# A change to a kernel

A Trainium2 kernel in raw Bass. Each change is traced through the code before it is run; then its result is given, and at the end why.

## The inputs

From the reference program:

~~~python
D_MODEL = 1024
BATCH = 1
SEQ = 512
DEPTH = 2
DEEPNORM_ALPHA = (2 * DEPTH) ** 0.25
DEEPNORM_BETA = (8 * DEPTH) ** -0.25
LN_EPS = 1e-5
ROPE_THETA = 500000.0
ROPE_FRACTION = 4
RWKV_HEAD_DIM = 64
RWKV_DIM = D_MODEL // 2
RWKV_HEADS = RWKV_DIM // RWKV_HEAD_DIM
DECAY_LORA = max(32, int(round(1.8 * D_MODEL ** 0.5 / 32)) * 32)
ICLR_LORA = max(32, int(round(1.8 * D_MODEL ** 0.5 / 32)) * 32)
GATE_LORA = max(32, int(round(0.6 * D_MODEL ** 0.8 / 32)) * 32)
RWKV_GN_EPS = 64e-5
RWKV_PROJ_COLS = 3 * RWKV_DIM + DECAY_LORA + ICLR_LORA + GATE_LORA
MOBA_HEAD_DIM = 128
MOBA_WIDTH = D_MODEL - RWKV_DIM
MOBA_HEADS = MOBA_WIDTH // MOBA_HEAD_DIM
MOBA_BLOCK = 256
MOBA_TOPK = 3
MOBA_Q_CHUNK = 16
AB_IN_COLS = RWKV_PROJ_COLS + 3 * MOBA_WIDTH
AB_OUT_COLS = RWKV_DIM + MOBA_WIDTH
DIL_PAIRS = ((128, 1), (512, 4), (2048, 16))
DIL_GROUPS = len(DIL_PAIRS)
DIL_HEAD_DIM = 128
DIL_HEADS = D_MODEL // DIL_HEAD_DIM
C_WIDTH = DIL_HEADS * DIL_HEAD_DIM
def setup_inputs(seed=0):
    out = dict(first_inputs(seed))
    for name, value in second_inputs(seed + 1).items():
        if name != "x":
            out[name + "_2"] = value
    return out
def setup_inputs(seed=0):
    import zlib
    import numpy as np
    out = dict(_drawn_inputs(seed))
    spreads = {}
    factors = {'ab_w_up': 8.0,
     'ab_a0': 6.435,
     'ab_k_k': 156.455,
     'ab_k_a': 8.0,
     'ab_lnx_g': 8.0,
     'ab_lnx_b': 8.0,
     's5_lambda_re_2': 200.0,
     'mix_gain_2': 3.59,
     'ln_mix_post_2': 3.131,
     'ln_ffn_pre_2': 3.376,
     'ln_ffn_post_2': 48.163,
     's5_lambda_im_2': 24.221,
     's5_b_re_2': 33.704,
     's5_b_im_2': 34.184,
     's5_c_re_2': 34.68,
     's5_c_im_2': 33.864,
     's5_log_dt_2': 24.345}
    for name, (base, spread) in spreads.items():
        noise = np.random.default_rng([zlib.crc32(name.encode()), seed]).standard_normal(out[name].shape)
        drawn = base * np.exp(spread * noise) if base else spread * noise
        out[name] = jnp.asarray(drawn.astype(out[name].dtype))
    for name, factor in factors.items():
        out[name] = (out[name] * factor).astype(out[name].dtype)
    return out
~~~

## The kernel

This version passes the check below. Parts that the changes do not touch are left out, as marked.

~~~python
from collections import namedtuple
from contextlib import ExitStack
import numpy as np
import concourse.bass as bass
from concourse import mybir
F32 = mybir.dt.float32
F32R = mybir.dt.float32r
BF16 = mybir.dt.bfloat16
ALU = mybir.AluOpType
ACT = mybir.ActivationFunctionType
AX = mybir.AxisListType
P = 128
T = 512
D = 1024
# ... lines 15 to 19 left out
NEG = -1e30
C = 64
NCH = T // C
NT = T // P
# ... lines 24 to 28 left out
GEMM_BANKS = (0, 1, 2, 3, 7)
SHIFT_BANK, MEAN_BANK, SQUARE_BANK = 4, 5, 6
# ... lines 31 to 35 left out
    at, out = 0, {}
# ... lines 37 to 52 left out
TILE = 4 * T
# ... lines 54 to 56 left out
MAP_AT, MAP_N = offsets(MAP_COLS)
MAP_BASE = 16512
at_of = lambda name: MAP_BASE + MAP_AT[name][0]
# ... lines 60 to 62 left out
LINE_AT = lambda i: at_of("lines") + i * TILE
INV2, SS2, INV, SQ0, SQ1, SUM, SSUM, DELTA = range(8)
# ... lines 65 to 70 left out
    inv = np.float32(500000.0) ** (-np.arange(16, dtype=np.float32) / np.float32(16))
# ... lines 72 to 88 left out
    return np.concatenate([a[k] for k in CONST_COLS], 1)
def mask_array():
    q, k = np.arange(P)[:, None], np.arange(P)[None]
    bias = lambda ok: np.where(ok, 0.0, NEG)
    i, j = q % 32, k % 32
    q4 = 4 * i + q // 32
    parts = {"identb": np.eye(P), "causal": bias(k <= q), "prev": bias(k >= q), "causal4": bias(k <= q4), "prev4": bias(k >= q4),
             "mod4": bias(j <= i)[:, 0:32], "mod16": bias(((i - j) % 4 == 0) & ((k < 96) | (j <= i))), "spare": np.zeros((P, 608))}
    return np.concatenate([parts[n] for n in MASK_COLS], 1).astype(np.float32)
class Core:
    def __init__(self, nc, io, ctx):
        self.nc, self.io = nc, io
        COUNTS.clear()
        sem = lambda n: ctx.enter_context(nc.semaphore(n))
        place = lambda n, shape, at, d=F32: nc.alloc_sbuf_tensor_at(n, shape, d, offset=at)
# ... lines 104 to 107 left out
        self.Y = place("Y", [P, KD, T], at_of("Y"))
        self.line = [place(f"line{i}", [P, T], LINE_AT(i)) for i in range(8)]
# ... lines 110 to 112 left out
        at, size = at_of("W"), KT * P * 4
        self.w_hi = [place(f"w_hi{i}", [P, KT * P], at + 2 * i * size, F32R) for i in range(SLOTS)]
        self.w_lo = [place(f"w_lo{i}", [P, KT * P], at + (2 * i + 1) * size, F32R) for i in range(SLOTS)]
        self.source = [place(n, [P, KD, T], at_of("S") + i * KD * TILE, F32R) for i, n in enumerate(("xh", "xl"))]
# ... lines 117 to 119 left out
        self.psum = [self.banks[:, i, :] for i in range(8)]
# ... lines 121 to 132 left out
    def const(self, name, rows=slice(None)):
        a, b = CONST_AT[name]
        return self.consts[rows, a:b]
# ... lines 136 to 138 left out
    def param(self, name, j=None):
        a, b = PARAM_AT[name]
        return self.params[:, a:b] if j is None else self.params[:, a + j:a + j + 1]
# ... lines 142 to 152 left out
    def wait_left(self, eng, i):
        eng.wait_ge(self.freed(i), self.turn_of[i] + 1)
# ... lines 155 to 158 left out
    def __init__(self, core, name, at=None, end=None):
        core.stage += 1
        self.core, self.nc, self.tag = core, core.nc, f"{name}{core.stage}_"
        self.ctx = ExitStack()
        self.own, self.cleared = [], []
        self.at, self.end = at_of("S") if at is None else at, end_of("W") if end is None else end
# ... lines 165 to 171 left out
    def sb(self, name, shape, dt=F32):
        n = 4
        for d in shape[1:]:
            n *= d
        at, self.at = self.at, self.at + (n + 31) // 32 * 32
        assert self.at <= self.end, (self.tag, name, self.at - self.end)
        return self.nc.alloc_sbuf_tensor_at(self.tag + name, shape, dt, offset=at)
    def placed(self, name, shape, at, dt=F32):
        return self.nc.alloc_sbuf_tensor_at(self.tag + name, shape, dt, offset=at)
    def sems(self, names, prefix=""):
        made = [self.nc.alloc_semaphore(self.tag + prefix + n) for n in names.split()]
        self.own += made
        return namedtuple("Semaphores", names)(*made)
    def block(self, pool=None):
        block = self.ctx.enter_context(self.nc.Block(no_gpsimd_drain=True))
        self.cleared, self.core.to_clear = self.core.to_clear, []
# ... lines 188 to 204 left out
def inv_root(act, out, src, sem, bias=0.0, scale=1.0):
    done(act, act.activation(out, src, ACT.Ln, bias=bias, scale=scale), sem)
    done(act, act.activation(out, out, ACT.Exp, scale=-0.5), sem)
# ... lines 208 to 213 left out
    def act(self, act, core, b, i):
        pass
    def dve(self, dve, core, b, i):
        pass
class Plain(Evac):
    def __init__(self, Z, off=0):
        self.Z, self.off = Z, off
    def act(self, act, core, b, i):
        act.activation(self.Z[:, b + self.off, :], core.bank(i), ACT.Copy).then_inc(core.freed(i), 1)
class Scaled(Evac):
    def __init__(self, Z, off, rms, scale=1.0):
        self.Z, self.off, self.rms, self.scale = Z, off, rms, scale
    def dve(self, dve, core, b, i):
        dve.wait_ge(self.rms.late.inv, 2)
        dve.scalar_tensor_tensor(self.Z[:, b + self.off, :], core.bank(i), self.scale, core.line[INV2][:],
                                 ALU.mult, ALU.mult).then_inc(core.freed(i), 1)
class Residual(Evac):
    def __init__(self, Y, X):
        self.Y, self.X = Y, X
    def dve(self, dve, core, b, i):
        dve.scalar_tensor_tensor(self.Y[:, b, :], self.X[:, b, :], ALPHA, core.bank(i), ALU.mult, ALU.add).then_inc(core.freed(i), 1)
# ... lines 235 to 237 left out
    def __init__(self, Y):
        self.Y = Y
    def dve(self, dve, core, b, i):
        dve.tensor_tensor(self.Y[:, b, :], self.Y[:, b, :], core.bank(i), ALU.add).then_inc(core.freed(i), 1)
# ... lines 242 to 244 left out
    def __init__(self, hh, hl, n, before=None):
        self.hh, self.hl, self.before = hh, hl, before
        self.off = before.off + n if before else 0
    def setup(self, st, tag):
        line = st.core.line
# ... lines 250 to 271 left out
    def __init__(self, hh, hl, rms):
        self.hh, self.hl, self.rms = hh, hl, rms
    def setup(self, st, tag):
        line = st.core.line
        self.gate, self.up, self.prod, self.sg = (line[i] for i in (SQ0, SQ1, SUM, SSUM))
# ... lines 277 to 287 left out
        inv = core.line[INV2][:]
# ... lines 289 to 306 left out
    def __init__(self, Z, at, params_in):
        self.Z, self.at, self.params_in = Z, at, params_in
    def setup(self, st, tag):
        pitch = 4 * (T + 8)
        self.tmp = [st.placed(f"{tag}tmp{i}", [P, T + 1], self.at + i * pitch) for i in range(2)]
# ... lines 312 to 316 left out
    def act(self, act, core, b, i):
        if b >= 2:
            act.wait_ge(self.s.mixed, b - 1)
        act.activation(self.tmp[b % 2][:, 1:T + 1], core.bank(i), ACT.Copy).then_inc(core.freed(i), 1)
    def dve(self, dve, core, b, i):
        tmp, diff = self.tmp[b % 2], self.diff[b % 2]
# ... lines 323 to 333 left out
    def __init__(self, Z, off, scale=1.0, before=None, n=0):
        self.Z, self.off, self.scale, self.before, self.n = Z, off, scale, before, n
    def setup(self, st, tag):
        line = st.core.line
        self.sw, self.sn, self.cs = (line[i][0:32, :] for i in (SUM, SSUM, DELTA))
        self.s = st.sems("swapped turned roped", tag)
    def act(self, act, core, b, i):
        act.activation(self.Z[:, b + self.off, :], core.bank(i), ACT.Copy, scale=self.scale).then_inc(core.freed(i), 1)
# ... lines 342 to 358 left out
    def __init__(self, core, st, tag):
        self.core = core
        s = st.sems("sq summed total inv", tag + "late_")
        self.sq, self.summed, self.total, self.inv = s
    def square(self, act, k):
        core = self.core
# ... lines 365 to 368 left out
        line = self.core.line
# ... lines 370 to 375 left out
        core = self.core
        pe.wait_ge(self.summed, KD - 1)
        pe.matmul(core.psum[MEAN_BANK], core.const("mean"), core.line[SS2][:], start=True, stop=True).then_inc(self.total, 1)
    def act(self, act):
        core = self.core
        act.wait_ge(self.total, 1)
        inv_root(act, core.line[INV2][:], core.psum[MEAN_BANK], self.inv, core.param("eps_rms"))
class LayerNorm:
    shifts = True
    def __init__(self, core, st, tag, gain, bias, parts, rms=False, spill=None):
        self.core, self.gain, self.bias, self.spill = core, gain, bias, spill
        self.xh, self.xl = parts
        self.s = st.sems("shift centred pre sq sum ssum delta e2 kept var inv less less_pool scaled src_hi x src_lo", tag + "ln_")
        self.src_hi, self.src_lo = self.s.src_hi, self.s.src_lo
        self.late = Late(core, st, tag) if rms else None
    def setup(self, b0):
        self.b0 = b0
# ... lines 393 to 398 left out
        core = self.core
# ... lines 400 to 402 left out
        core, s = self.core, self.s
        delta, e2, mean = core.psum[MEAN_BANK], core.psum[SQUARE_BANK], core.const("mean")
# ... lines 405 to 413 left out
        core, s, Y = self.core, self.s, self.core.Y
# ... lines 415 to 428 left out
        core, s = self.core, self.s
# ... lines 430 to 437 left out
        core, s, Y, line = self.core, self.s, self.core.Y, self.core.line
# ... lines 439 to 453 left out
        core, s, line = self.core, self.s, self.core.line
# ... lines 455 to 471 left out
        core, s, Y, line = self.core, self.s, self.core.Y, self.core.line
# ... lines 473 to 504 left out
    def __init__(self, core, st, tag, post, parts=None, pre=None, restored=None):
        self.core, self.post, self.pre, self.restored = core, post, pre, restored
# ... lines 507 to 512 left out
        self.b0 = b0
    def pe_tail(self, pe):
        core, s = self.core, self.s
# ... lines 516 to 523 left out
        core, s = self.core, self.s
# ... lines 525 to 531 left out
        core, s, line = self.core, self.s, self.core.line
# ... lines 533 to 544 left out
        core, s, line = self.core, self.s, self.core.line
# ... lines 546 to 553 left out
        core, s, X, Y, line = self.core, self.s, self.core.X, self.core.Y, self.core.line
# ... lines 555 to 585 left out
    def __init__(self, st, src, parts, landed=None):
        self.src, self.landed = src, landed
        self.xh, self.xl = parts
        s = st.sems("src_hi src_lo", "split_")
        self.src_hi, self.src_lo = s
# ... lines 591 to 597 left out
class Hidden:
    late = None
    def __init__(self, parts, lo=None, before=0):
        self.xh, self.xl = parts
        self.src_lo, self.before = lo, before
    def high(self, act, k):
        pass
    def low(self, dve, k):
        pass
class Product:
    def __init__(self, core, st, tag, n_blocks, kts, segments, source, norm=None, beside=(), ring=GEMM_BANKS, ahead=()):
        self.core, self.source, self.norm, self.beside = core, source, norm, beside
        self.ahead = ahead
        self.kts, self.U = kts, len(kts)
        self.u0, self.b0 = core.n_units, core.n_blocks
        self.n_blocks, self.n = n_blocks, n_blocks * self.U
# ... lines 614 to 626 left out
    def __init__(self, core, st, parts, aside=None, split_before=False, split_on=False):
        self.core, self.parts, self.aside = core, parts, aside
        self.u0, self.end = parts[0].u0, parts[-1].u0 + parts[-1].n
        self.n_head = 0 if split_before else SLOTS
        self.splits = self.end + SLOTS if split_on else self.end
# ... lines 632 to 634 left out
        core = self.core
# ... lines 636 to 640 left out
        core, upto = self.core, min(self.splits + RAW, len(self.core.stream))
# ... lines 642 to 806 left out
def attention(core, name, heads, kinds, bias=None, end=None):
    nc = core.nc
    G = len(kinds)
    H = len(heads)
    K = heads[0]["k"].shape[0]
# ... lines 812 to 994 left out
        def pool(gp):
            for i in range(2):
                gp.memset(diag[i][:], 0.0).then_inc(s.zeroed, 1)
# ... lines 998 to 1287 left out
    def __init__(self, core, st, x):
        self.core, self.x = core, x
        self.l, self.cum = core.line[SUM], core.line[SSUM]
        self.parts = st.placed("gate_parts", [P, T], LINE_AT(DELTA), BF16)
        self.mid = st.placed("gate_mid", [P, T], LINE_AT(DELTA) + 2 * T, BF16)
        self.s = st.sems("biased log zeroed row split low", "gate_")
# ... lines 1294 to 1340 left out
class Forget:
# ... lines 1342 to 1385 left out
    def mix(self, pe, i):
        core, s = self.core, self.s
        h, qb = self.items[i]
        rows = HALF_ROWS[h % 2]
# ... lines 1390 to 1409 left out
    def act(self, act, j):
# ... lines 1411 to 1428 left out
        if 1 <= i <= 16:
            h, qb = self.items[i - 1]
            rows = HALF_ROWS[h % 2]
            act.wait_ge(s.mixed, i)
            act.activation(self.v[rows, h // 2, qb * P:(qb + 1) * P], core.psum[7][rows, 0:P], ACT.Copy).then_inc(s.mixed_out, 1)
    def dve(self, dve, j):
        pass
# ... lines 1436 to 1442 left out
    def normalise(self, dve, j):
        s = self.s
        i = self.item(j)
        if 0 <= i < 16:
            n = (self.items[i][1] + 1) * P
            dve.wait_ge(s.expd, i + 1)
# ... lines 1449 to 1458 stand in the diff
    def middle(self, pe, j):
        self.forget.middle(pe, j)
# ... lines 1461 to 1486 stand in the diff
        if i:
# ... lines 1488 to 1496 stand in the diff
        ident = core.const("ident")
        if step == "begin":
            ml = slice(32, 36)
            for c in range(2):
                for b in range(NT):
                    mm = pe.transpose(core.psum[3 + c][:, b * P:(b + 1) * P], Y[:, 6 + c, b * P:(b + 1) * P], ident)
                mm.then_inc(s.vt, 1)
            for b in range(NT):
                mm = pe.matmul(core.psum[5][:, 4 * b:4 * b + 4], self.source[:, b * P:(b + 1) * P], ident[ml, 32:36], start=True, stop=True)
            mm.then_inc(s.vt, 1)
# ... lines 1507 to 1518 stand in the diff
                self.score(pe, i + 1)
            else:
                pe.wait_ge(s.weight, i + 1)
# ... lines 1522 to 1580 stand in the diff
        elif isinstance(step, int):
            i = step
            h, j = self.items[i]
            n = T - j * P
            dve.wait_ge(s.weight, i + 1)
            if i >= 2:
                dve.wait_ge(s.heads_sum, i - 1)
            dve.tensor_tensor(self.PT[:, i % 2, 0:n], self.E[:, i % 2, 0:n], core.psum[3 + i % 2][:, 0:n], ALU.mult).then_inc(s.weight_done, 1)
# ... lines 1589 to 1641 stand in the diff
            for c in range(2):
                act.wait_ge(s.tok, 3 + c)
                act.activation(self.tokK[:, c], core.psum[2].rearrange("p (n t) -> p n t", t=C), ACT.Copy).then_inc(s.tok_out, 1)
        elif step == "out":
            act.wait_ge(s.o_ready, 1)
            for c in range(2):
                act.activation(core.Y[:, 2 + c, :], core.psum[c], ACT.Copy).then_inc(s.o_out, 1)
# ... lines 1649 to 1656 stand in the diff
    def gather(self, dve, i):
        core, s = self.core, self.s
        m = 6 if i == 0 else i - 1
        mask = core.const("lmask")[:, m * C:(m + 1) * C].rearrange("p (o t) -> p o t", o=1).broadcast_to([P, 2 * NCH, C])
        bank = core.banks[:, 0:2, :].rearrange("p c (n t) -> p (c n) t", t=C)
        to = (self.part if i else self.S)[:].rearrange("p c n t -> p (c n) t")
        dve.wait_ge(s.pairs, i + 1)
        if i > 1:
            dve.wait_ge(s.summed, i - 1)
        dve.tensor_tensor(to, bank, mask, ALU.mult).then_inc(s.masked, 1)
        if i:
# ... lines 1668 to 1682 stand in the diff
            dve.tensor_copy(self.elast[:], chunks(qe[:])[:, :, :, C - 1]).then_inc(s.last, 1)
            dve.wait_ge(s.last, 1)
            dve.memset(self.elast[:, :, 0:1], 0.0).then_inc(s.last, 1)
            dve.wait_ge(s.last, 2)
            for c in range(2):
                decay = self.elast[:, c, 0:NCH - 1].rearrange("p (o n) -> p o n", o=1).broadcast_to([P, C, NCH - 1])
                dve.tensor_copy(self.spread[:, c].rearrange("p (v n) -> p v n", v=C), decay).then_inc(s.decay0, 1)
            dve.tensor_tensor(qe[:], qe[:], self.q, ALU.mult).then_inc(s.qe_done, 1)
            dve.wait_ge(s.k, 1)
            dve.wait_ge(s.eke, 1)
# ... lines 1693 to 1707 left out
    def pairs(self, pe, lhs, rhs):
        for c in range(2):
            for n in range(NCH):
                cols = slice(n * C, (n + 1) * C)
                for half in HALF_ROWS:
                    mm = pe.matmul(self.core.psum[c][half, cols], lhs[half, c, cols], rhs[half, c, cols], start=True, stop=True)
        mm.then_inc(self.s.pairs, 1)
    def tok(self, pe, bank, src, c):
        ident = self.core.const("ident")
        for n in range(NCH):
            for half in HALF_ROWS:
                mm = pe.matmul(self.core.psum[bank][half, n * C:(n + 1) * C], src[half, c, n * C:(n + 1) * C], ident[half, half], start=True, stop=True)
# ... lines 1720 to 1726 stand in the diff
            pe.wait_ge(s.tok_out, 2)
            pe.wait_ge(s.k, 1)
            self.pairs(pe, self.kk, self.q)
            pe.wait_ge(s.ke_done, 1)
# ... lines 1731 to 1742 left out
        elif step == "out":
# ... lines 1744 to 1747 left out
            for c in range(2):
                for n in range(NCH):
                    cols = slice(n * C, (n + 1) * C)
# ... lines 1751 to 1760 left out
class HeadTiles(Evac):
    def __init__(self, ring, heads):
        self.ring, self.heads = ring, heads
# ... lines 1764 to 1784 left out
    def dve(self, dve, core, b, i):
# ... lines 1786 to 1788 left out
        n, rows = 4 * h + r, slice(0, 32)
# ... lines 1790 to 1800 left out
class Dilated:
# ... lines 1802 to 1804 left out
    def __init__(self, core, st, ring, parts):
# ... lines 1806 to 1945 left out
    def __init__(self, core, st, at):
        self.core = core
        self.A, self.th, self.sq = ([st.placed(f"{n}{j}", [P, T], at + (2 * i + j) * TILE) for j in range(2)]
                                    for i, n in enumerate(("A", "th", "s5sq")))
        self.inv, self.wglu = st.placed("s5inv", [P, T], at + 6 * TILE), st.placed("wglu", [P, 512], at + 7 * TILE)
        self.s = st.sems("wglu_in square poly tanh_in tanhed halved gelu glu sigm glued sq total inv normed", "s5_")
# ... lines 1952 to 2016 left out
class HeadNorms:
    ORDER = (4, 5, 2, 3, 6, 7)
    GATES = {2: 4, 3: 5, 6: 14, 7: 15}
    def __init__(self, core, st, Z, hgrn, mlstm):
        self.core, self.Z, self.hgrn, self.mlstm = core, Z, hgrn, mlstm
        self.sq, self.inv = core.line[INV2], core.line[SS2]
        spare = st.placed("sig7", [P, T], at_of("consts") + 4 * CONST_AT["ropec"][0])
        self.sig = {2: core.line[SQ0], 3: core.line[SQ1], 6: core.line[SUM], 7: spare}
        self.s = st.sems("sig squared total log inv normed gated silu", "norm_")
    def act(self, act, step):
        core, s = self.core, self.s
        if step == "sig":
            for i, g in self.GATES.items():
                act.activation(self.sig[i][:], self.Z[:, g, :], ACT.Sigmoid).then_inc(s.sig, 1)
            return
        i = self.ORDER.index(step)
# ... lines 2033 to 2039 stand in the diff
        act.wait_ge(s.total, i + 1)
        if i:
            act.wait_ge(s.normed, i)
        act.activation(self.inv[:], core.psum[2], ACT.Ln, bias=core.param("eps_rms"), scale=1.0 / 64).then_inc(s.log, 1)
        act.wait_ge(s.log, i + 1)
        act.activation(self.inv[:], self.inv[:], ACT.Exp, scale=-0.5).then_inc(s.inv, 1)
# ... lines 2046 to 2056 left out
    def dve(self, dve, step):
# ... lines 2058 to 2063 left out
        dve.scalar_tensor_tensor(y, y, core.param("gain", step), self.inv[:], ALU.mult, ALU.mult).then_inc(s.normed, 1)
        if step in self.GATES:
            n = i - 1
            dve.wait_ge(s.sig, list(self.GATES).index(step) + 1)
            dve.wait_ge(s.normed, i + 1)
            dve.tensor_tensor(y, y, self.sig[step][:], ALU.mult).then_inc(s.gated, 1)
# ... lines 2070 to 2088 stand in the diff
        @block.scalar
        def _(act):
            for part, step in order:
# ... lines 2092 to 2246 left out
    def act(self, act, j):
        pass
# ... lines 2249 to 2294 left out
def load_and_project(core, Z):
    with Stage(core, "load") as st:
# ... lines 2297 to 2301 left out
        scale = P ** -0.5
# ... lines 2303 to 2318 left out
def up(core, st, tag, parts, source, h, before=None):
    n = h[0].shape[1]
    e = SquaredRelu(*h, n, before)
    parts.append(Product(core, st, f"up{tag}_", n, (KD,), [(n, e)], source))
    return e
def down(core, st, tag, parts, h, first, made=None, norm=None):
    n = h[0].shape[1]
    out = Residual(core.Y, core.X) if first else Accumulate(core.Y)
    source = Hidden(h, made.s.hidden_lo, made.off) if made else Hidden(h)
    parts.append(Product(core, st, f"down{tag}_", KD, (KD,) * (n // KD), [(KD, out)], source, norm))
def first_layers(core, O):
    with Stage(core, "first") as st:
# ... lines 2331 to 2333 left out
        made = up(core, st, 0, parts, ln1, h)
# ... lines 2335 to 2337 left out
def dilated_layer(core):
    with Stage(core, "dil") as st:
        x, h = core.source, core.hidden[PIECE[0]]
        ln2 = LayerNorm(core, st, "b", "ln2g0", "ln2b0", x)
# ... lines 2342 to 2352 left out
        h = core.hidden[PIECE[1]]
        made = up(core, st, "a", parts, ln1, h)
        down(core, st, "a", parts, h, True, made)
        def pool(gp):
# ... lines 2357 to 2363 stand in the diff
        sn, cs = st.placed("sin", [P, 8, T], at), st.placed("cos", [P, 8, T], at + 8 * TILE)
        Cc = st.placed("s5c", [P, 2, 8, 32], at_of("consts") + 4 * CONST_AT["ropec"][0] + 4608)
        BT = st.placed("s5b", [P, 2, 2, P], at_of("masks") + 2 * MASK_AT["causal4"][0])
# ... lines 2367 to 2389 stand in the diff
        x, h = core.source, core.hidden[FT]
        s = st.sems("restored stored_sp stored_act")
        mixed = RmsPost(core, st, "a", "post", x, "fpre", restored=s.restored)
        final = RmsPost(core, st, "b", "fpost")
        parts = [Product(core, st, "out_", KD, (KD,), [(KD, Plain(core.Y))], Split(st, core.Y, x), mixed)]
        for half in range(2):
            up = Gated(*h, mixed)
# ... lines 2397 to 2399 left out
        def pool(gp):
            mixed.pool(gp)
            final.pool(gp)
# ... lines 2403 to 2409 left out
def program(nc, io):
    with ExitStack() as ctx:
# ... lines 2412 to 2416 left out
        place = lambda n, shape, at: nc.alloc_sbuf_tensor_at(n, shape, F32, offset=at)
        Z, O = place("Z1", [P, 27, T], Z1_AT), place("O", [P, KD, T], LINE_AT(3))
        load_and_project(core, Z)
        heads = [dict(q=[Z[:, 15 + h, :]], k=Z[:, 19 + h, :], v=Z[:, 23 + h, :], out=O[:, 4 + h, :], row=0) for h in range(4)]
        attention(core, "moba", heads, ["causal"])
        rwkv(core, Z, O)
# ... lines 2423 to 2430 stand in the diff
STREAMS += [(f"{n}_0_{i}", kts, b) for i in range(2) for n, kts, b in (("w1", (KD,), 16), ("w2", (KD, KD), 8))]
STREAMS += [("w_c_in", (KD,), 40), ("w_c_out", (KD,), 8)]
STREAMS += [(f"{n}_1_{i}", (KD,), 8) for i in range(4) for n in ("w1", "w2")]
STREAMS += [("w_in2", (KD,), 25), ("w_out2", (KD,), 8),
            ("w_gu_0", (KD,), 2 * FT), ("w_down_0", (6, 5), 8), ("w_gu_1", (KD,), 2 * FT), ("w_down_1", (6, 5), 8)]
def weight_units(w, kt):
    K, N = w.shape
    w = w.reshape(K // (kt * P), kt, P, N // P, P)
    return np.ascontiguousarray(w.transpose(3, 0, 2, 1, 4)).reshape(-1, P, kt * P)
# ... lines 2440 to 2443 left out
def layout(i):
    a = {k: np.asarray(v) for k, v in i.items()}
    io = {"x": a["x"][0].reshape(T, KD, P).transpose(2, 1, 0).reshape(P, KD * T), "consts": const_array(), "masks": mask_array()}
# ... lines 2447 to 2456 left out
    w = a["w_in_2"][0]
    W = 256
    gates = np.zeros((D, P), w.dtype)
# ... lines 2460 to 2466 stand in the diff
    for h in range(2):
        both = np.stack([m[:, h * fh:(h + 1) * fh].reshape(D, FT, P) for m in (gate, up)], 2)
        io[f"w_gu_{h}"] = weight_units(both.reshape(D, 2 * fh), 8)
        rows = down[h * fh:(h + 1) * fh]
        rows = np.concatenate([rows, np.zeros((12 * P - fh, D), rows.dtype)], 0)
# ... lines 2472 to 2505 left out
def kernel(**inputs):
# ... lines 2507 to 2510 left out
    io = {n: nc.dram_tensor(f"in_{n}", v.shape, mybir.dt.from_np(v.dtype), kind="ExternalInput").ap() for n, v in arrays.items()}
    io["out"] = nc.dram_tensor("out_x", (P, KD * T), F32, kind="ExternalOutput").ap()
    io["kept"] = nc.dram_tensor("kept", (P, KD * T), F32, kind="Internal").ap()
# ... lines 2514 to 2517 left out
~~~

## The check

Each version is built for the chip and then run in the instruction-level simulator with its race detector on. The run must end, and the outputs must be finite and agree with the reference within bounds. A version can fail by a data race, a semaphore race, a deadlock, NaN or inf, wrong values, a read of memory that it has not written, or a refusal by the build. The simulator fills memory that was never written with NaN and refuses most reads of bytes that still belong to an earlier tile.

## Change 1, to the kernel above

~~~diff
--- before.py
+++ after.py
@@ -1449,10 +1449,58 @@
             dve.reciprocal(self.inv[:], self.sum[:]).then_inc(s.inverted, 1)
             dve.wait_ge(s.inverted, i + 1)
             dve.tensor_scalar(self.prob[:, 0:n], self.prob[:, 0:n], self.inv[:], None, ALU.mult).then_inc(s.prob_ready, 1)
+class LateInputs:
+    def __init__(self, core):
+        at = at_of("H") + 2 * PIECE[1] * TILE
+        place = lambda n, i, k: core.nc.alloc_sbuf_tensor_at(n, [P, k, T], F32, offset=at + i * TILE)
+        self.conv, self.second, self.first, self.b = (place(n, i, k) for n, i, k in
+                                                      (("ml_conv", 0, 4), ("hg_delta1", 4, 2), ("hg_delta0", 8, 2), ("hg_b", 10, 2)))
+class Prepare:
+    LOGS, SUMS, CONV = 19, 20, 21
+    def __init__(self, core, st, Z, scan, to):
+        self.core, self.Z, self.scan, self.to = core, Z, scan, to
+        self.s = st.sems("log logsig b conv delta", "late_")
+    def act(self, act, j):
+        core, s, tmp, f = self.core, self.s, self.to.first, self.Z[:, 2:4, :]
+        if j == self.LOGS:
+            core.wait_left(act, self.b0 + 10)
+            act.wait_ge(self.scan.s.x_used, 4)
+            act.activation(tmp[:], f, ACT.Abs).then_inc(s.log, 1)
+            act.wait_ge(s.log, 1)
+            act.activation(tmp[:], tmp[:], ACT.Exp, scale=-1.0).then_inc(s.log, 1)
+            act.wait_ge(s.log, 2)
+            act.activation(tmp[:], tmp[:], ACT.Ln, bias=1.0).then_inc(s.log, 1)
+    def dve(self, dve, j):
+        core, s, tmp, b, f = self.core, self.s, self.to.first, self.to.b, self.Z[:, 2:4, :]
+        if j == self.SUMS:
+            dve.wait_ge(s.log, 3)
+            dve.scalar_tensor_tensor(tmp[:], f, 0.0, tmp[:], ALU.min, ALU.subtract).then_inc(s.logsig, 1)
+            dve.wait_ge(s.logsig, 1)
+            for c in range(2):
+                dve.tensor_tensor_scan(b[:, c, :], core.const("chunk"), tmp[:, c, :], 0.0, ALU.mult, ALU.add).then_inc(s.b, 1)
+        c = j - self.CONV
+        if 0 <= c < 4:
+            conv, z = self.to.conv[:, c, :], self.Z[:, 10 + c, :]
+            tap = lambda k: core.param("conv", 4 * c + k)
+            core.wait_left(dve, self.b0 + 11 + c)
+            dve.wait_ge(self.scan.s.x_used, 4)
+            dve.tensor_scalar(conv, z, tap(3), None, ALU.mult).then_inc(s.conv, 1)
+            for back in (1, 2, 3):
+                dve.wait_ge(s.conv, 4 * c + back)
+                dve.scalar_tensor_tensor(conv[:, back:], z[:, 0:T - back], tap(3 - back), conv[:, back:], ALU.mult, ALU.add).then_inc(s.conv, 1)
+    def pool(self, gp):
+        s, b = self.s, self.to.b
+        gp.wait_ge(s.b, 2)
+        for i, (m, to) in enumerate(((1, self.to.first), (2, self.to.second))):
+            if i:
+                gp.wait_ge(self.scan.s.x_used, 6)
+            d, bb = Hgrn.blocks(to[:], m), Hgrn.blocks(b[:], m)
+            gp.tensor_tensor(d, bb, bb[:, :, m - 1:m].broadcast_to([P, T // m, 2 * m]), ALU.subtract).then_inc(s.delta, 1)
+        gp.wait_ge(s.delta, 2)
 class BesideProjection:
-    def __init__(self, gates, forget, scan, b0):
-        self.gates, self.forget, self.scan = gates, forget, scan
-        gates.b0 = forget.b0 = scan.b0 = b0
+    def __init__(self, gates, forget, scan, prepare, b0):
+        self.gates, self.forget, self.scan, self.prepare = gates, forget, scan, prepare
+        gates.b0 = forget.b0 = scan.b0 = prepare.b0 = b0
     def pe(self, pe, j):
         self.forget.pe(pe, j)
         self.scan.pe(pe, j)
@@ -1461,26 +1509,34 @@
     def act(self, act, j):
         self.gates.act(act, j)
         self.forget.act(act, j)
+        self.prepare.act(act, j)
     def dve(self, dve, j):
         self.gates.dve(dve, j)
         self.forget.maxima(dve, j)
         self.scan.dve(dve, j)
         self.forget.normalise(dve, j)
+        self.prepare.dve(dve, j)
 class Mlstm:
-    def __init__(self, core, st, Z, source, low, at):
-        self.core, self.Z = core, Z
+    def __init__(self, core, st, Z, source, low, conv, at):
+        self.core, self.Z, self.conv = core, Z, conv
         self.source, self.top, self.low_row = source[32:36], source[64:68], low[32:36]
-        self.conv, self.sig = st.placed("conv", [P, 4, T], at), st.placed("sig", [P, 4, T], at + 4 * TILE)
-        self.vtok = st.placed("vtok", [P, 2, NT, P], at + 8 * TILE)
-        self.E, self.PT = (st.placed(n, [P, 2, T], at + i * TILE) for n, i in (("E", 10), ("PT", 12)))
+        self.E, self.PT = (st.placed(n, [P, 2, T], at + i * TILE) for n, i in (("E", 6), ("PT", 12)))
         self.low, self.den = st.placed("low", [P, T], at + 14 * TILE), st.placed("den", [P, T], at + 15 * TILE)
+        self.sig, self.vaug = st.sb("ml_sig", [P, 4, T]), st.sb("ml_vaug", [P, 4, NT, P])
+        self.parts, self.mid = st.sb("ml_parts", [P, T], BF16), st.sb("ml_mid", [P, T], BF16)
+        self.rest = st.placed("ml_rest", [P, T], LINE_AT(SUM))
         self.gtok = st.placed("gtok", [P, NT, 4], LINE_AT(DELTA))
         self.items = [(h, j) for h in range(4) for j in range(NT)]
-        self.s = st.sems("conv sig silu vt vt_out gt_out scores weight weight_done heads_sum lows low_out den_out inv h_out", "ml_")
+        self.s = st.sems("zeroed ones row split sig silu vt vt_out gt_out scores weight weight_done heads_sum lows low_out den_out inv h_out", "ml_")
+    def pool(self, gp):
+        s = self.s
+        gp.memset(self.parts[:], 0.0).then_inc(s.zeroed, 1)
+        for h in range(4):
+            gp.memset(self.vaug[:, h, :, HALF_ROWS[1 - h % 2]], 1.0).then_inc(s.ones, 1)
     def score(self, pe, i):
         core, s = self.core, self.s
         h, j = self.items[i]
-        c, rows, ml = h // 2, HALF_ROWS[h % 2], slice(64, 68)
+        c, rows = h // 2, HALF_ROWS[h % 2]
         n = T - j * P
         if i >= 2:
             pe.wait_ge(s.weight_done, i - 1)
@@ -1488,9 +1544,9 @@
             pe.wait_ge(s.weight, i)
         if i == 8:
             pe.wait_ge(s.low_out, 1)
-        sel = core.const("sel").rearrange("p (h k) -> p h k", k=P)
+        selb = core.const("sel").bitcast(BF16).rearrange("p (h k two) -> p h k two", k=P, two=2)[:, :, :, 1]
         pe.matmul(core.psum[3 + i % 2][:, 0:n], self.conv[rows, 2 + c, j * P:(j + 1) * P], self.conv[rows, c, j * P:T], start=True, stop=True)
-        pe.matmul(core.psum[5][:, 0:n], sel[ml, h, :], self.top[:, j * P:T], start=True, stop=False)
+        pe.matmul(core.psum[5][:, 0:n], selb[0:96, h, :], self.parts[0:96, j * P:T], start=True, stop=False)
         pe.matmul(core.psum[5][:, 0:P], core.mask("identb"), core.mask("prev"), start=False, stop=True).then_inc(s.scores, 1)
     def pe(self, pe, step):
         core, s, Y = self.core, self.s, self.core.Y
@@ -1507,12 +1563,13 @@
         elif step == "silu":
             pe.wait_ge(s.silu, 4)
             pe.wait_ge(s.gt_out, 1)
-            pe.wait_ge(s.vt_out, 2)
+            pe.wait_ge(s.vt_out, 4)
+            pe.wait_ge(s.split, 3)
             self.score(pe, 0)
         elif isinstance(step, int):
             i = step
             h, j = self.items[i]
-            c, rows, ml = h // 2, HALF_ROWS[h % 2], slice(32, 36)
+            c, ml = h // 2, slice(32, 36)
             n, cols = T - j * P, slice(j * P, T)
             sel = core.const("sel").rearrange("p (h k) -> p h k", k=P)
             if i % 8 != 7:
@@ -1522,59 +1579,64 @@
                 for e in range(2):
                     mm = pe.matmul(core.psum[5][HALF_ROWS[e], :], sel[ml, 2 * c + e, 0:64], self.low_row, start=True, stop=True)
                 mm.then_inc(s.lows, 1)
-            if i % 8 == 0 and c:
-                pe.wait_ge(s.h_out, c)
+            if i == 0:
+                pe.wait_ge(s.ones, 4)
+            if i == 8:
+                pe.wait_ge(s.h_out, 2)
             pe.wait_ge(s.weight_done, i + 1)
-            pe.matmul(core.psum[6][rows, cols], self.vtok[:, c, j, rows], self.PT[:, i % 2, 0:n], start=j == 0, stop=j == NT - 1)
-            pe.matmul(core.psum[7][rows, cols], core.const("ones")[:, 0:64], self.PT[:, i % 2, 0:n], start=j == 0,
+            pe.matmul(core.psum[6 + h % 2][:, cols], self.vaug[:, h, j, :], self.PT[:, i % 2, 0:n], start=j == 0,
                       stop=j == NT - 1).then_inc(s.heads_sum, 1)
             if i == 7:
                 self.score(pe, i + 1)
     def act(self, act, step):
         core, s = self.core, self.s
         if step == "begin":
-            for c in range(2):
+            for h in range(4):
+                c, rows = h // 2, HALF_ROWS[h % 2]
                 act.wait_ge(s.vt, c + 1)
-                act.activation(self.vtok[:, c], core.psum[3 + c].rearrange("p (b k) -> p b k", k=P), ACT.Copy).then_inc(s.vt_out, 1)
+                act.activation(self.vaug[:, h, :, rows], core.psum[3 + c].rearrange("p (b k) -> p b k", k=P)[:, :, rows], ACT.Copy).then_inc(s.vt_out, 1)
             act.wait_ge(s.vt, 3)
             act.activation(self.gtok[:], core.psum[5][:, 0:4 * NT].rearrange("p (b k) -> p b k", k=4), ACT.Copy).then_inc(s.gt_out, 1)
-        elif step in ("conv0", "conv1", "conv2", "conv3"):
-            c = int(step[4])
-            act.wait_ge(s.conv, 4 * c + 4)
-            act.activation(self.sig[:, c, :], self.conv[:, c, :], ACT.Sigmoid).then_inc(s.sig, 1)
+        elif step == "sig":
+            for c in range(4):
+                act.activation(self.sig[:, c, :], self.conv[:, c, :], ACT.Sigmoid).then_inc(s.sig, 1)
         elif isinstance(step, int):
             i = step
             h, j = self.items[i]
-            n = T - j * P
+            c, n = h // 2, T - j * P
             act.wait_ge(s.scores, i + 1)
             if i >= 2:
                 act.wait_ge(s.weight_done, i - 1)
             act.activation(self.E[:, i % 2, 0:n], core.psum[5][:, 0:n], ACT.Exp, bias=self.gtok[:, j, h:h + 1]).then_inc(s.weight, 1)
+            if j == NT - 1:
+                act.wait_ge(s.heads_sum, i + 1)
+                if h == 2:
+                    act.wait_ge(s.h_out, 2)
+                act.activation(self.den[HALF_ROWS[h % 2], :], core.psum[6 + h % 2][HALF_ROWS[1 - h % 2], :], ACT.Abs).then_inc(s.den_out, 1)
             if i % 8 == 7:
-                c = h // 2
                 act.wait_ge(s.lows, c + 1)
-                if c:
-                    act.wait_ge(s.h_out, c)
                 act.activation(self.low[:], core.psum[5], ACT.Exp).then_inc(s.low_out, 1)
-                act.wait_ge(s.heads_sum, i + 1)
-                act.activation(self.den[:], core.psum[7], ACT.Abs).then_inc(s.den_out, 1)
-                act.wait_ge(s.den_out, 3 * c + 2)
+                act.wait_ge(s.den_out, 4 * c + 3)
                 act.activation(self.den[:], self.den[:], ACT.Ln).then_inc(s.den_out, 1)
-                act.wait_ge(s.den_out, 3 * c + 3)
+                act.wait_ge(s.den_out, 4 * c + 4)
                 act.activation(self.den[:], self.den[:], ACT.Exp, scale=-1.0).then_inc(s.inv, 1)
     def dve(self, dve, step):
-        core, s, Z, conv = self.core, self.s, self.Z, self.conv
-        if step in ("conv0", "conv1", "conv2", "conv3"):
-            c = int(step[4])
-            tap = lambda j: core.param("conv", 4 * c + j)
-            dve.tensor_scalar(conv[:, c, :], Z[:, 10 + c, :], tap(3), None, ALU.mult).then_inc(s.conv, 1)
-            for back in (1, 2, 3):
-                dve.wait_ge(s.conv, 4 * c + back)
-                dve.scalar_tensor_tensor(conv[:, c, back:], Z[:, 10 + c, 0:T - back], tap(3 - back), conv[:, c, back:],
-                                         ALU.mult, ALU.add).then_inc(s.conv, 1)
+        core, s, conv = self.core, self.s, self.conv
+        if step == "begin":
+            rest, parts, mid, h = self.rest, self.parts, self.mid, slice(64, 68)
+            dve.wait_ge(s.zeroed, 1)
+            dve.tensor_copy(parts[h], self.top).then_inc(s.split, 1)
+            dve.wait_ge(s.split, 1)
+            dve.tensor_tensor(rest[h], self.top, parts[h], ALU.subtract).then_inc(s.row, 1)
+            dve.wait_ge(s.row, 1)
+            dve.tensor_copy(mid[h], rest[h]).then_inc(s.row, 1)
+            dve.wait_ge(s.row, 2)
+            dve.tensor_tensor(rest[h], rest[h], mid[h], ALU.subtract).then_inc(s.row, 1)
+            dve.tensor_copy(parts[32:36], mid[h]).then_inc(s.split, 1)
+            dve.wait_ge(s.row, 3)
+            dve.tensor_copy(parts[0:4], rest[h]).then_inc(s.split, 1)
         elif step == "silu":
             for c in range(4):
-                dve.wait_ge(s.conv, 4 * c + 4)
                 dve.wait_ge(s.sig, c + 1)
                 scale = 1.0 if c < 2 else 64 ** -0.5
                 dve.scalar_tensor_tensor(conv[:, c, :], conv[:, c, :], scale, self.sig[:, c, :], ALU.mult, ALU.mult).then_inc(s.silu, 1)
@@ -1589,53 +1651,44 @@
             if i % 8 == 7:
                 c = h // 2
                 dve.wait_ge(s.low_out, c + 1)
-                dve.wait_ge(s.den_out, 3 * c + 1)
+                dve.wait_ge(s.den_out, 4 * c + 2)
                 dve.tensor_tensor(self.den[:], self.den[:], self.low[:], ALU.max).then_inc(s.den_out, 1)
                 dve.wait_ge(s.inv, c + 1)
-                dve.tensor_tensor(core.Y[:, 6 + c, :], core.psum[6], self.den[:], ALU.mult).then_inc(s.h_out, 1)
+                for e, rows in enumerate(HALF_ROWS):
+                    dve.tensor_tensor(core.Y[rows, 6 + c, :], core.psum[6 + e][rows, :], self.den[rows, :], ALU.mult).then_inc(s.h_out, 1)
 class Hgrn:
     LEVELS = (1, 2, 4, 8, 16, 32)
-    def __init__(self, core, st, Z):
-        self.core = core
-        self.b, self.kk, self.tmp, self.qe, self.ke = (st.sb("hg_" + n, [P, 2, T]) for n in ("b", "k", "tmp", "qe", "ke"))
+    def __init__(self, core, st, Z, made):
+        self.core, self.b = core, made.b
+        self.kk, self.qe, self.ke = (st.sb("hg_" + n, [P, 2, T]) for n in ("k", "qe", "ke"))
         self.W = [st.sb(f"hg_W{i}", [P, 2, T]) for i in range(2)]
         self.S, self.part = st.sb("hg_S", [P, 2, NCH, C]), st.sb("hg_part", [P, 2, NCH, C])
         self.tokV, self.tokK = (st.sb("hg_" + n, [P, 2, NCH, C]) for n in ("tokV", "tokK"))
         self.elast = st.sb("hg_elast", [P, 2, NCH])
         self.H, self.spread = (st.sb("hg_" + n, [P, 2, C * (NCH - 1)]) for n in ("H", "spread"))
-        self.delta = [self.tmp, st.sb("hg_delta", [P, 2, T])]
+        self.delta = [made.first, made.second]
         self.q, self.f, self.v = Z[:, 0:2, :], Z[:, 2:4, :], core.Y[:, 2:4, :]
-        self.s = st.sems("part ln k logsig b rest eb eke last decay0 qe_done ke_done delta expd half w_ready pairs masked summed "
+        self.s = st.sems("k rest eb eke last decay0 qe_done ke_done delta expd half w_ready pairs masked summed "
                          "tok tok_out products states o_ready o_out", "hg_")
     @staticmethod
     def blocks(ap, m):
         return ap.rearrange("p c (n u) -> p (c n) u", u=2 * m)
     def pool(self, gp):
         s, b = self.s, self.b
-        gp.wait_ge(s.b, 2)
-        for i, m in enumerate(self.LEVELS):
-            if i >= 2:
-                gp.wait_ge(s.expd, 2 * i - 2)
+        for i, m in list(enumerate(self.LEVELS))[2:]:
+            gp.wait_ge(s.expd, 2 * i - 2)
             d, bb = self.blocks(self.delta[i % 2][:], m), self.blocks(b[:], m)
             gp.tensor_tensor(d, bb, bb[:, :, m - 1:m].broadcast_to([P, T // m, 2 * m]), ALU.subtract).then_inc(s.delta, 1)
-        gp.wait_ge(s.delta, len(self.LEVELS))
+        gp.wait_ge(s.delta, len(self.LEVELS) - 2)
     def act(self, act, step):
-        core, s, tmp, b, ke, qe = self.core, self.s, self.tmp, self.b, self.ke, self.qe
-        if step == "decay":
-            act.preload_act_table_set(LOG_TABLE)
-            act.activation(tmp[:], self.f, ACT.Abs).then_inc(s.part, 1)
-            act.wait_ge(s.part, 1)
-            act.activation(tmp[:], tmp[:], ACT.Exp, scale=-1.0).then_inc(s.part, 1)
-            act.wait_ge(s.part, 2)
-            act.activation(tmp[:], tmp[:], ACT.Ln, bias=1.0).then_inc(s.ln, 1)
-        elif step == "keys":
+        core, s, b, ke, qe = self.core, self.s, self.b, self.ke, self.qe
+        if step == "keys":
             act.activation(self.kk[:], self.f, ACT.Sigmoid, scale=-1.0).then_inc(s.k, 1)
             for c in range(2):
                 act.wait_ge(s.tok, c + 1)
                 act.activation(self.tokV[:, c], core.psum[c].rearrange("p (n t) -> p n t", t=C), ACT.Copy).then_inc(s.tok_out, 1)
         elif step == "carry":
             act.preload_act_table_set(LOG_TABLE)
-            act.wait_ge(s.b, 2)
             act.activation(qe[:], b[:], ACT.Exp).then_inc(s.eb, 1)
             act.wait_ge(s.rest, 1)
             act.activation(ke[:], ke[:], ACT.Exp).then_inc(s.eke, 1)
@@ -1649,8 +1702,8 @@
         elif isinstance(step, int):
             i, m = step, self.LEVELS[step]
             w, d = self.blocks(self.W[i % 2][:], m), self.blocks(self.delta[i % 2][:], m)
-            act.wait_ge(s.delta, i + 1)
             if i >= 2:
+                act.wait_ge(s.delta, i - 1)
                 act.wait_ge(s.pairs, i)
             act.activation(w[:, :, 0:m], d[:, :, 0:m], ACT.Exp, scale=-1.0).then_inc(s.expd, 1)
             act.activation(w[:, :, m:], d[:, :, m:], ACT.Exp).then_inc(s.expd, 1)
@@ -1668,15 +1721,9 @@
             dve.wait_ge(s.masked, i + 1)
             dve.tensor_tensor(self.S[:], self.S[:], self.part[:], ALU.add).then_inc(s.summed, 1)
     def dve(self, dve, step):
-        core, s, tmp, b, ke, qe, kk = self.core, self.s, self.tmp, self.b, self.ke, self.qe, self.kk
-        if step == "decay":
-            dve.wait_ge(s.ln, 1)
-            dve.scalar_tensor_tensor(tmp[:], self.f, 0.0, tmp[:], ALU.min, ALU.subtract).then_inc(s.logsig, 1)
-            dve.wait_ge(s.logsig, 1)
-            for c in range(2):
-                dve.tensor_tensor_scan(b[:, c, :], core.const("chunk"), tmp[:, c, :], 0.0, ALU.mult, ALU.add).then_inc(s.b, 1)
+        core, s, b, ke, qe, kk = self.core, self.s, self.b, self.ke, self.qe, self.kk
+        if step == "keys":
             b64 = self.blocks(b[:], 32)
-            dve.wait_ge(s.b, 2)
             dve.tensor_tensor(self.blocks(ke[:], 32), b64[:, :, C - 1:C].broadcast_to([P, 2 * NCH, C]), b64, ALU.subtract).then_inc(s.rest, 1)
         elif step == "carry":
             dve.wait_ge(s.eb, 1)
@@ -1720,7 +1767,7 @@
         mm.then_inc(self.s.tok, 1)
     def pe(self, pe, step):
         core, s, tokV, tokK = self.core, self.s, self.tokV, self.tokK
-        if step == "decay":
+        if step == "keys":
             self.tok(pe, 0, self.v, 0)
             self.tok(pe, 1, self.v, 1)
         elif step == "carry":
@@ -2033,7 +2080,7 @@
         if step in (2, 3):
             act.wait_ge(self.hgrn.s.o_out, step - 1)
         if step in (6, 7):
-            act.wait_ge(self.mlstm.s.h_out, step - 5)
+            act.wait_ge(self.mlstm.s.h_out, 2 * (step - 5))
         if i:
             act.wait_ge(s.total, i)
         act.activation(self.sq[:], core.Y[:, step, :], ACT.Square).then_inc(s.squared, 1)
@@ -2070,19 +2117,21 @@
             if step in (2, 3):
                 dve.wait_ge(s.gated, n)
                 dve.tensor_tensor(y, y, self.Z[:, self.GATES[step], :], ALU.mult).then_inc(s.silu, 1)
-def late_mixers(core, Z, gates):
+def late_mixers(core, Z, gates, made):
     with Stage(core, "late") as st:
         scan = S5Finish(core, st, at_of("X"))
-        hgrn = Hgrn(core, st, Z)
-        mlstm = Mlstm(core, st, Z, core.line[SSUM], gates, at_of("H") + 2 * PIECE[1] * TILE)
+        hgrn = Hgrn(core, st, Z, made)
+        mlstm = Mlstm(core, st, Z, core.line[SSUM], gates, made.conv, at_of("H") + 2 * PIECE[1] * TILE)
         norms = HeadNorms(core, st, Z, hgrn, mlstm)
-        order = [(hgrn, "decay"), (mlstm, "begin"), (scan, 0), (scan, 1), (hgrn, "keys"), (norms, "sig"),
-                 (mlstm, "conv0"), (mlstm, "conv1"), (scan, 2), (mlstm, "conv2"), (mlstm, "conv3"), (scan, 3), (mlstm, "silu"),
-                 (hgrn, "carry"), (scan, 4), (hgrn, 0), (mlstm, 0), (norms, 4), (mlstm, 1), (hgrn, 1), (mlstm, 2), (norms, 5),
+        order = [(scan, 0), (scan, 1), (mlstm, "begin"), (hgrn, "keys"), (mlstm, "sig"), (scan, 2), (mlstm, "silu"), (norms, "sig"),
+                 (scan, 3), (hgrn, "carry"), (scan, 4), (hgrn, 0), (mlstm, 0), (norms, 4), (mlstm, 1), (hgrn, 1), (mlstm, 2), (norms, 5),
                  (mlstm, 3), (hgrn, 2), (mlstm, 4), (mlstm, 5), (hgrn, 3), (mlstm, 6), (mlstm, 7), (hgrn, 4), (mlstm, 8),
                  (mlstm, 9), (hgrn, 5), (mlstm, 10), (hgrn, "last"), (mlstm, 11), (hgrn, "states"), (mlstm, 12), (hgrn, "out"),
                  (mlstm, 13), (norms, 2), (mlstm, 14), (norms, 3), (mlstm, 15), (norms, 6), (norms, 7)]
-        block = st.block(hgrn.pool)
+        def pool(gp):
+            mlstm.pool(gp)
+            hgrn.pool(gp)
+        block = st.block(pool)
         @block.sync
         def _(sp):
             scan.sp(sp)
@@ -2357,7 +2406,7 @@
             ln2.pool(gp)
             ln1.pool(gp)
         Chain(core, st, parts, split_before=True, split_on=True).run(st, pool=pool)
-def second_layers(core, Z, gates):
+def second_layers(core, Z, gates, made):
     with Stage(core, "second") as st:
         x, h = core.source, core.hidden[PIECE[1]]
         at = at_of("H") + 2 * PIECE[1] * TILE
@@ -2367,23 +2416,25 @@
         spilled = st.sems("spilled").spilled
         ln2 = LayerNorm(core, st, "b", "ln2g1", "ln2b1", x, rms=True, spill=spilled)
         tables, whole = s5_tables(core, st, cs, sn, Cc)
-        parts, made = [], None
+        parts, tiles = [], None
         for i in range(1, 4):
-            made = up(core, st, i, parts, Hidden(x), h, made)
-            down(core, st, i, parts, h, False, made, ln2 if i == 3 else None)
+            tiles = up(core, st, i, parts, Hidden(x), h, tiles)
+            down(core, st, i, parts, h, False, tiles, ln2 if i == 3 else None)
         Y = core.Y
         scan = S5Scan(core, st, Y[:, 0:2, :], sn, cs, Cc, BT, whole, ln2.late, spilled)
         rows = GateRows(core, st, gates[:, 0, :])
         forget = Forget(core, st, Z[:, 6:8, :], Z[:, 8:10, :], Y[:, 4:6, :], rows, at_of("consts") + 4 * CONST_AT["ropec"][0])
-        beside = BesideProjection(rows, forget, scan, core.n_blocks)
+        prepare = Prepare(core, st, Z, scan, made)
+        beside = BesideProjection(rows, forget, scan, prepare, core.n_blocks)
         put = lambda n, Z, off, scale=1.0: (n, Scaled(Z, off, ln2, scale))
         segments = [put(2, Y, 0), put(1, gates, 0), put(2, Z, 6, 64 ** -0.5), put(2, Z, 8), put(2, Y, 4),
-                    put(4, Z, 0), put(2, Y, 2), put(2, Z, 4), put(4, Z, 10), put(2, Y, 6), put(2, Z, 14)]
+                    put(2, Z, 2), put(4, Z, 10), put(2, Z, 0), put(2, Y, 2), put(2, Z, 4), put(2, Y, 6), put(2, Z, 14)]
         parts.append(Product(core, st, "in_", 25, (KD,), segments, ln2, beside=(beside,), ring=GEMM_BANKS + (0, 1, 2) * 7))
         def pool(gp):
             tables(gp)
             ln2.pool(gp)
             scan.pool(gp)
+            prepare.pool(gp)
         Chain(core, st, parts, split_before=True).run(st, pool=pool, scalar_first=scan.load)
 def feed_forward(core):
     with Stage(core, "ffn") as st:
@@ -2423,8 +2474,9 @@
         first_layers(core, O)
         dilated_layer(core)
         Z, gates = place("Z2", [P, 16, T], at_of("H")), place("gates", [P, 1, T], LINE_AT(INV))
-        second_layers(core, Z, gates)
-        late_mixers(core, Z, gates[:, 0, :])
+        made = LateInputs(core)
+        second_layers(core, Z, gates, made)
+        late_mixers(core, Z, gates[:, 0, :], made)
         feed_forward(core)
 PIECE = (16, 8)
 STREAMS = [("w_ab_in", (KD,), 27), ("w_ab_out", (KD,), 8)]
@@ -2460,7 +2512,8 @@
     gates[:, 0:4] = w[:, 8 * W:8 * W + 4]
     gates[:, 32:36] = w[:, 12 * W + 4:12 * W + 8]
     gates[:, 64:68] = w[:, 12 * W + 8:12 * W + 12]
-    io["w_in2"] = weight_units(np.concatenate([w[:, :W], gates, w[:, 5 * W:8 * W], w[:, W:5 * W], w[:, 8 * W + 4:12 * W + 4]], 1), 8)
+    io["w_in2"] = weight_units(np.concatenate([w[:, :W], gates, w[:, 5 * W:8 * W], w[:, 2 * W:3 * W], w[:, 8 * W + 4:10 * W + 4], w[:, W:2 * W],
+                                                 w[:, 3 * W:5 * W], w[:, 10 * W + 4:12 * W + 4]], 1), 8)
     io["w_out2"] = weight_units(a["w_out_2"][0], 8)
     gate, up, down = a["w_ffn_gate_2"][0], a["w_ffn_up_2"][0], a["w_ffn_down_2"][0]
     fh = FT * P
~~~

### Trace

1. The hunks in order.
 - `LateInputs` places conv, second, first and b at H + 16 tiles, offsets 0, 4, 8 and 10.
 - `Prepare` moves the Hgrn logs, sums, first two deltas and the Mlstm convolution into the second stage.
 - `BesideProjection` calls it.
 - `Mlstm` gets `vaug`, bf16 `parts`/`mid`, `rest` on line SUM, banks 6 and 7 per head parity, and new counts for `vt_out`, `den_out` and `h_out`.
 - `Hgrn` drops "decay" and renumbers `delta`.
 - `HeadNorms` waits on doubled `h_out`.
 - `late_mixers` reorders its steps and adds a pool function.
 - `second_layers` reorders segments.
 - `layout` reorders weight columns.

2. Placement. In the second stage `sn` is tiles 0-7 and `cs` tiles 8-15 of the same base, so conv lies on sn 0-3, second on sn 4-5, first on cs 0-1 and b on cs 2-3. Can a table still be in use? ACT's first write of `tmp` follows `act.wait_ge(self.scan.s.x_used, 4)`, the conv write follows the same wait on DVE, and `second` follows `x_used` 6. `b` is written after `s.log` 3, which follows ACT's wait. If `x_used` counts finished table indices, 4 and 6 are exact. The increment is in left-out lines.

3. Late-stage placement from that base: conv 0-3, delta1 4-5, E 6-7, delta0 8-9, b 10-11, PT 12-13, low 14, den 15. No pair overlaps. In `st.sb`, b, tmp and delta leave (6 tiles); sig 4, vaug 4, and parts plus mid 1 tile enter: 3 tiles, 6144 bytes of growth. The end of W cannot be formed from the printed lines.

4. Segment numbers: Y0 0-1, gates 2, Z6 3-4, Z8 5-6, Y4 7-8, Z2 9-10, Z10 11-14, Z0 15-16, Y2 17-18, Z4 19-20, Y6 21-22, Z14 23-24. LOGS waits for `b0 + 10`, whose DVE evacuation follows block 9 on the FIFO DVE queue. Conv c waits for block 11 + c, which is Z[10 + c]. Column groups: 2W:3W to Z2, 8W+4:10W+4 to Z10, W:2W to Z0, 3W:5W to Y2 and Z4, 10W+4:12W+4 to Y6 and Z14. All 25 blocks match the old destinations.

5. Prepare's counts. `log` reaches 1, 2, 3 with a wait between the in-place steps. `logsig` 1 precedes both scans, `b` reaches 2, and the pool waits for 2 before overwriting `first`, which the scans read. Conv for c = 0 waits 1, 2, 3; for c = 3, 13, 14, 15. Four increments per c agree.

6. Hgrn. `first` holds m = 1 and `second` m = 2, matching `delta[0]` and `delta[1]`. The pool starts at i = 2 with `expd` 2, at i = 3 with 4, at i = 5 with 8. ACT waits `delta` 1 at level 2 and 4 at level 5; the pool's final count is 4. The removed waits on `b` are replaced by the stage change.

7. Split of `top`. The DVE waits `zeroed` 1, copies rows 64-67, waits `split` 1, subtracts, waits `row` 1, copies mid, waits `row` 2, subtracts, then copies to rows 32-35 and 0-3, the last after `row` 3. Both SBUF inputs of each subtraction start at partition 64, the same quadrant. PE waits `split` 3 before score 0. Rows 0-95 of `parts` are written by the memset. `[:, :, :, 1]` is the high half of each fp32, bf16 1.0. Whether `sel` has ones in rows 0-3 is left out.

8. Banks 6 and 7. Head 0 writes all 128 partitions of bank 6 at i = 0 with `start`, over 512 columns; j = 1, 2, 3 accumulate on narrower columns. Head 1 takes bank 7. At i = 8 PE waits `h_out` 2, which follows both readers of head 0 and head 1. No open groups share a bank: the Trainium skill's PSUM page makes a start clear bits over bank and quadrants, and here each group owns its bank. `vaug` halves: ACT fills four, `vt_out` 4; the pool fills the ones, `ones` 4 waited at i = 0.

9. `den_out`: c = 0 gives Abs 1 at i = 3, Abs 2 at i = 7, DVE max waits 2 and makes 3, Ln waits 3 and makes 4, Exp waits 4. For c = 1 the same runs 5, 6, 7, 8. At i = 11 ACT waits `h_out` 2 before overwriting `den`; this also covers `low` at i = 15. Final `h_out` is 4, and norms wait 2 and 4.

10. Deadlock near i = 7: ACT gives weight 8, PE issues lows, DVE gives `weight_done` 8, PE gives `heads_sum` 8, ACT passes both and gives `low_out`, and PE's score 8 then runs. At i = 3 PE's score 4 needs weight 4, already given before ACT's `heads_sum` wait. No cycle.

11. Line SUM. `rest` is written and read by DVE in "begin"; `self.sig[6]` is the same line, written by ACT in `(norms, "sig")` with no wait of its own. What orders them? ACT's printed waits between are `vt` and `tok` from PE, neither following DVE. PE waits `split` 3, but ACT's "silu" step is empty. `(scan, 2)` stands between on both queues, after "begin" on DVE; if its ACT part waits on a DVE result of that step, the pair is ordered through DVE's FIFO. Those lines are left out. The new order moves `(norms, "sig")` from before `(scan, 2)` to after it and "silu", which fits such an ordering but does not show it.

12. `order` again: PE's tok into banks 0 and 1 now follows scan 0 and 1 rather than preceding them; ACT's copy still waits `tok` c + 1. Scan's banks are left out.

13. Weighing. All counts, column groups, halves and bank turns examined agree. The riskiest new access is ACT's write of line SUM against DVE's `rest`; only `(scan, 2)` can close it, and a data race is the first failure if it does not. Table reuse under `x_used` comes next, held by the waits of 4 and 6. No printed line gives a certain failure, so a pass is forecast with moderate confidence.

Verdict before the run: it passes the check (chance of passing: 57 in 100).

### Result

The version passed the check. It also gave the right result on a Trainium2 chip.

## Why change 1 passed

A near version failed with a data race:

~~~text
RaceCondition: Single-core race (core 0)
READ(Y_53) without proper synchronization with prior op WRITE(Y_53) which is DVE instruction #1388, but this READ is only synchronized with DVE instructions through #1387.
Prior Instruction I-16578 : DVE TensorTensor wait:S[late7_ml_inv]>=2 out=[dt.float32@Y_53_set+3584:[[4096, 64], [1, 512]]] in=[dt.float32@banks_set+3072:[[4096, 64], [1, 512]], dt.float32@late7_den_16176_set:[[512, 64], [1, 512]]] op=AluOpType.mult  update:S[late7_ml_h_out]++1
[cut]
~~~

From that version to this one:

~~~diff
--- before.py
+++ after.py
@@ -2081,5 +2081,5 @@
             act.wait_ge(self.hgrn.s.o_out, step - 1)
         if step in (6, 7):
-            act.wait_ge(self.mlstm.s.h_out, step - 5)
+            act.wait_ge(self.mlstm.s.h_out, 2 * (step - 5))
         if i:
             act.wait_ge(s.total, i)
~~~

The place where the near version broke is the count of `h_out`. `Mlstm.dve` now writes each `core.Y[rows, 6 + c, :]` in two instructions, one per half of the rows, each incrementing `h_out`; four increments arrive where two did. `HeadNorms.act` therefore waits `2 * (step - 5)`: 2 for step 6, 4 for step 7.

The near version kept `step - 5`. Step 7 then waits for 2, which the pair for c = 0 already meets. Its message names the unordered write: offset 3584 is 7 * 512, so `Y[:, 7, :]`; input offset 3072 is bank 6; the wait is `late7_ml_inv` at 2. That is c = 1, rows 0 to 63, the third increment. The read is cut off; likely it is ACT's `Square` of step 7. ACT was ordered only through #1387, likely the `max` into `den` that its `den_out` wait covers.

Step 6 with a wait of 1 was covered anyway: ACT had already waited `act.wait_ge(s.h_out, 2)` at h = 2.

The deciding rule comes from the code and the message: a wait must reach at least all increments up to the last write it is to cover, unless that write is covered anyway, as for step 6. Other reuse of `h_out` uses 2: PE at i = 8 and ACT at h = 2.

The trace in hindsight. The forecast was right. Step 9 decided it: `h_out` ends at 4 and the norms wait 2 and 4, though it did not follow the halves of `Y` into the reader.

Step 3 is false: "parts plus mid 1 tile". `sb` starts from `n = 4` whatever the dtype, so each reserves 2048 bytes and the two take 2 tiles. "3 tiles, 6144 bytes of growth" should be 4 tiles, 8192 bytes.

Steps 2, 11 and 12 rested on left-out lines. The pass shows no race found over line SUM, no early table reuse, no bank clash and enough space; it does not show which line of `(scan, 2)` orders `rest` against `sig[6]`.

To carry over. When one write that signals a semaphore is split into several signalling writes, recount every wait on that semaphore, also in other classes, so each covers the last of the split writes.
